# A change to a kernel

A Trainium2 kernel in raw Bass. Each change is traced through the code before it is run; then its result is given, and at the end why.

## The inputs

From the reference program:

~~~python
D_MODEL = 1024
BATCH = 1
SEQ = 512
DEPTH = 1
NSA_HEADS = 8
NSA_KV_HEADS = 2
NSA_HEAD_DIM = 64
NSA_GROUP = NSA_HEADS // NSA_KV_HEADS
NSA_WIDTH = NSA_HEADS * NSA_HEAD_DIM
CMP_BLOCK = 32
CMP_STRIDE = 16
SLC_BLOCK = 64
SLC_TOPK = 16
WINDOW = 512
Q_BLOCK = 128
FORCE_SCORE = 1e4
NEG_INF = -1e30
RWKV_HEADS = 8
RWKV_HEAD_DIM = 64
RWKV_WIDTH = RWKV_HEADS * RWKV_HEAD_DIM
DECAY_RANK = 64
ICLR_RANK = 64
VRES_RANK = 32
GATE_RANK = 128
LNX_EPS = 1e-5 * RWKV_HEAD_DIM
D_FF = 2816
CONV_WIDTH = 3
EPS = 1e-6
NSA_Q_COLS = NSA_WIDTH
NSA_KV_COLS = NSA_KV_HEADS * NSA_HEAD_DIM
NSA_GATE_COLS = NSA_HEADS * 3
RWKV_SPLITS = (RWKV_WIDTH, RWKV_WIDTH, RWKV_WIDTH, DECAY_RANK, ICLR_RANK, GATE_RANK)
RWKV_COLS = sum(RWKV_SPLITS)
MERGE_COLS = 2 * D_MODEL
IN_SPLITS = (NSA_Q_COLS, NSA_KV_COLS, NSA_KV_COLS, NSA_KV_COLS, NSA_KV_COLS, NSA_KV_COLS, NSA_KV_COLS, NSA_GATE_COLS, RWKV_COLS, MERGE_COLS)
IN_COLS = sum(IN_SPLITS)
DEPTH_2 = 2
N_MIXERS = 4
N_MOD = 9
def setup_inputs(seed=0):
    out = dict(first_inputs(seed))
    for name, value in second_inputs(seed + 1).items():
        if name != "x":
            out[name + "_2"] = value
    return out
def setup_inputs(seed=0):
    import zlib
    import numpy as np
    out = dict(_drawn_inputs(seed))
    spreads = {}
    factors = {'qk_gain': 5.349,
     'cmp_pe': 4.624,
     'rwkv_k_k': 5.445,
     'rwkv_ln_b': 8.0,
     'diff_lambda_2': 3.183,
     'diff_subln_g_2': 3.251}
    for name, (base, spread) in spreads.items():
        noise = np.random.default_rng([zlib.crc32(name.encode()), seed]).standard_normal(out[name].shape)
        drawn = base * np.exp(spread * noise) if base else spread * noise
        out[name] = __import__('jax').numpy.asarray(drawn.astype(out[name].dtype))
    for name, factor in factors.items():
        out[name] = (out[name] * factor).astype(out[name].dtype)
    return out
~~~

## The kernel

This version passes the check below. Parts that the changes do not touch are left out, as marked.

~~~python
from contextlib import ExitStack
import numpy as np
import concourse.bass as bass
from concourse import mybir
F32 = mybir.dt.float32
F32R = mybir.dt.float32r
I32 = mybir.dt.int32
ALU = mybir.AluOpType
ACT = mybir.ActivationFunctionType
AX = mybir.AxisListType
P = 128
S = 512
TT = S // P
D = 1024
KD = D // P
FF = 2816
KF = FF // P
DOWN = [(0, 8), (8, 7), (15, 7)]
SLOT = KD * P
LAG = 3
APART = 376
NSTAGE = 4
# ... lines 23 to 30 left out
NC = (S - CMP_BLOCK) // CMP_STRIDE + 1
# ... lines 32 to 93 left out
ROOTS = ((0, 5), (5, 8))
SQUARE_AT = {4 * h + 12: h for h in range(6)}
# ... lines 96 to 127 stand in the diff
    steps = []
    for G in range(NG):
# ... lines 130 to 141 stand in the diff
class Segment:
    def __init__(self, name, first, tile, shapes, tiles):
# ... lines 144 to 164 stand in the diff
            f = int(s.name[3:])
            for G in range(NG):
# ... lines 167 to 172 stand in the diff
    seg = plan_stream()
    place, load_of = plan_loads(seg)
    units = [(s, n) for s in seg.values() for n in range(len(s.shapes))]
    with ExitStack() as ctx:
        def sb(name, shape, dt=F32, on=ctx):
            return on.enter_context(nc.sbuf_tensor(name, shape, dt))
        def sem(name):
            return ctx.enter_context(nc.semaphore(name))
# ... lines 181 to 184 left out
        xT = sb("xT", [P, KD, S])
# ... lines 186 to 188 left out
        w_hi = sb("w_hi", [P, 2, SLOT], F32R)
        w_lo = sb("w_lo", [P, 2, SLOT], F32R)
# ... lines 191 to 195 left out
        if second_block:
# ... lines 197 to 201 left out
            gates = sb("gates", [P, 2, 3, KD])
# ... lines 203 to 216 left out
        psum = ctx.enter_context(nc.psum_tensor("psum", [P, 8, S], F32))
        tables = sem("tables")
# ... lines 219 to 224 left out
        lo_done = sem("lo_done")
        unit_done = sem("unit_done")
        x_ready = sem("x_ready")
# ... lines 228 to 293 left out
        st_prod = sem("st_prod")
# ... lines 295 to 297 left out
        st_s3_in = [sem("st_s3_in0"), sem("st_s3_in1")]
        st_s4_in = [sem("st_s4_in0"), sem("st_s4_in1")]
# ... lines 300 to 306 stand in the diff
        turned = sem("turned")
        out_copied = sem("out_copied")
# ... lines 309 to 370 left out
        _, hid_hi, hid_lo, s_buf, hid, taps = phase(
            ("apart_ffn", [P, APART], F32), ("hid_hi", [P, KF, S], F32R), ("hid_lo", [P, KF, S], F32R),
            ("s_buf", [P, 2, S], F32), ("hid", [P, 2, S], F32), ("taps", [P, 2, S], F32))
        _, dif_hi, dif_lo, w2_hi, w2_lo, hid2_hi, hid2_lo, hraw = phase(
            ("apart_st", [P, APART], F32), ("dif_hi", [P, 3, 4, HALF], F32R), ("dif_lo", [P, 3, 4, HALF], F32R),
            ("w2_hi", [P, 3, 4 * P], F32R), ("w2_lo", [P, 3, 4 * P], F32R), ("hid2_hi", [P, 4, 7, HALF], F32R),
            ("hid2_lo", [P, 4, 7, HALF], F32R), ("hraw", [P, 8, HALF], F32))
        _, hsum, _, hdif = phase(
            ("apart_sum", [P, APART + 2 * 12 * HALF + 6 * 4 * P + 7 * HALF], F32), ("hsum", [P, KD, S], F32),
            ("apart_dif", [P, 12 * HALF], F32), ("hdif", [P, 4, 4, HALF], F32))
        s_of = [norm_t[:].rearrange("p a (b n) -> p (a b) n", b=2), rexp[:].rearrange("p a t n -> p (a t n)").rearrange(
            "p (q n) -> p q n", q=4)]
        uq = c_act[:].rearrange("p (q n) -> p q n", q=4)
# ... lines 384 to 386 left out
        qk_hi, qk_lo, v_tok, PT, es, ovar, raw_v = phase(
            ("qk_hi", [P, 2 * KD, S], F32R), ("qk_lo", [P, 2 * KD, S], F32R), ("v_tok", [P, TT, D], F32),
            ("PT", [P, 2, TT, S], F32), ("es", [P, DIFF_HEADS * TT, 2], F32), ("ovar", [P, DIFF_HEADS * TT], F32),
            ("raw_v", [P, 2, S], F32))
# ... lines 391 to 419 left out
        NORM = {n: n for n in range(9)}
# ... lines 421 to 430 left out
        def before(f, steps):
            return steps * (f - 2)
        def step_of(f, name, G):
            return before(f, N_PE) + ST_PE.index((name, G)) + 1
        def split_of(f, name, G):
            return before(f, N_SPLIT) + ST_SPLIT.index((name, G)) + 1
        def ups_to(f, G):
            return before(f, len(UPS)) + UPS.index(G) + 1
        def x_halves(f, G, name):
# ... lines 440 to 459 stand in the diff
            if name in ("a", "b"):
                return stage[:, place[f, G, "ab".index(name)] % NSTAGE, 0:2 * n]
# ... lines 462 to 478 stand in the diff
            was = load_of[place_of - NSTAGE]
            if isinstance(was, int):
                eng.wait_ge(lo_done, was + 1)
            else:
                f, G, e = was
                eng.wait_ge(st_lo, split_of(f, "b" if e else "a", G))
        def source(c, i=0):
# ... lines 486 to 492 stand in the diff
                    k0 = DOWN[n % 3][0] * P
                    return w[n // 3, :, k0:k0 + kt * P]
# ... lines 495 to 501 left out
        def group_source(f, G):
            kind, at = GROUPS[G]
# ... lines 504 to 509 left out
        def _(sp):
# ... lines 511 to 514 left out
            def load(c, i=0):
                c, i = fixed(c, i)
                kt, cols = shape_of(c)
                at = place[c]
                if isinstance(i, int):
                    slot_free(sp, at)
                else:
                    sp.wait_ge(lo_done, c + 4 * i - NSTAGE + 1)
                sp.dma_start(stage[:, at % NSTAGE, 0:kt * cols], source(c, i)).then_inc(loaded[at % NSTAGE], 16)
            def load_group(f, G):
                n, w = group_kp(G) * P, group_source(f, G)
                for e in range(2):
                    q = place[f, G, e]
                    slot_free(sp, q)
                    sp.dma_start(stage[:, q % NSTAGE, 0:2 * n], w[:, 2 * n * e:2 * n * (e + 1)]).then_inc(loaded[q % NSTAGE], 16)
                if G >= 2:
                    sp.wait_ge(st_lo, split_of(f, "q", G - 2))
# ... lines 532 to 538 stand in the diff
                sp.dma_start(a22_buf[G % 2][:, 0:n], w[:, 4 * n:5 * n]).then_inc(st_a22[G % 2], 16)
            for s in seg.values():
                if s.name == "mix_in":
# ... lines 542 to 555 left out
                    for dst, src in ((low_up[:], "low_up"), (g_up[:], "g_up"), (rmask, "rmask"),
                                     (mask_in, "masks")):
                        sp.dma_start(dst, A[src]).then_inc(rw_in, 16)
                    for n in range(17, 27):
                        load(s.first + n)
                elif s.name.startswith("ffn"):
                    for n in range(4):
# ... lines 563 to 574 stand in the diff
                        load(s.first + n)
                    if s.name == "pool":
                        sp.wait_ge(unit_done, s.first)
                        sp.dma_start(band[:], A["band"]).then_inc(tables, 16)
# ... lines 579 to 584 left out
        def _(pool):
# ... lines 586 to 600 left out
            def gather(n_norm, k):
                if 1 <= k <= ADDS:
                    at = adds_before(n_norm) + k
                    pool.wait_ge(sq_done, KD * NORM[n_norm] + k + 1)
                    if k >= 2:
                        pool.wait_ge(acc_done, at - 1)
                    pool.tensor_tensor(sq_sum, sq(n_norm, 0) if k == 1 else sq_sum, sq(n_norm, k),
                                       ALU.add).then_inc(acc_done, 1)
# ... lines 609 to 681 left out
            def ffn(f, n_norm):
# ... lines 683 to 686 left out
                for G in range(NG):
                    sum_s4(f, G)
# ... lines 689 to 705 stand in the diff
                pool.wait_ge(raw_done, m + 1)
                if m >= 2:
# ... lines 708 to 719 left out
        def _(act):
            def hi(c, i=0):
                c, i = fixed(c, i)
                if c >= NU:
                    return
                kt, cols = shape_of(c)
                at = place[c]
# ... lines 727 to 735 stand in the diff
                at = KD * NORM[n_norm] + k
                act.wait_ge(x_ready, at + 1)
                if k >= 2 and n_norm in POOLED:
                    act.wait_ge(acc_done, adds_before(n_norm) + max(k - 2, 1))
                elif k >= 2:
                    act.wait_ge(ssq_done, sums_before(n_norm) + k - 1)
                act.activation(sq(n_norm, k), xT[:, k], ACT.Square).then_inc(sq_done, 1)
            def warm(func):
                if warm_count[0]:
                    act.wait_ge(warmed, warm_count[0])
                warm_count[0] += 1
                act.activation(warm_out[:], eps[:, 0:1], func).then_inc(warmed, 1)
# ... lines 748 to 796 left out
            def down(f, n_norm):
# ... lines 798 to 804 left out
            def ffn(f, n_norm):
                s = seg[f"ffn{f}"]
                c = s.first
                def part_hi(name, G):
                    if name in ("a", "b"):
                        q = place[f, G, "ab".index(name)]
                        act.wait_ge(loaded[q % NSTAGE], 16 * (q // NSTAGE + 1))
                        act.wait_ge((st_s1_in if name == "a" else st_s3_in)[G % 2],
                                    16 * (before(f, NG // 2) + G // 2 + 1))
                        if G:
                            act.wait_ge(st_prod, step_of(f, "P5" if name == "a" else "P7", G - 1))
                        else:
                            act.wait_ge(unit_done, ring_of(f, name) + 1)
                    elif name == "s2":
                        act.wait_ge(st_s2, before(f, NG) + G + 1)
                        if G:
                            act.wait_ge(st_prod, step_of(f, "P6", G - 1))
                    elif name == "s4":
                        act.wait_ge(st_s4_in[G % 2], 16 * (before(f, NG // 2) + G // 2 + 1))
                        if G:
                            act.wait_ge(st_prod, step_of(f, "P3", G - 1))
                    else:
                        act.wait_ge(st_a22[G % 2], 16 * (before(f, NG // 2) + G // 2 + 1))
                        if G:
                            act.wait_ge(st_prod, step_of(f, "P4", G - 1))
                    act.activation(w_part(0, name, group_kp(G)), raw_part(f, name, G), ACT.Copy).then_inc(st_hi, 1)
                def snap(name, G):
                    kind, p = GROUPS[G]
                    if name == "s1":
                        if p > 1:
                            if kind == "g":
# ... lines 836 to 842 stand in the diff
                    p = GROUPS[G][1]
                    sp_ = s_of[p % 2]
                    if name == "12":
                        act.wait_ge(st_row1, ups_to(f, G))
                        act.activation(sp_[:, 0:2], sp_[:, 0:2], ACT.Silu).then_inc(st_silu, 1)
                    elif name == "21":
                        act.wait_ge(st_prod, step_of(f, "P4", G))
                        act.activation(sp_[:, 3], beta(G), ACT.Silu, scale=-1.0).then_inc(st_silu, 1)
# ... lines 851 to 862 stand in the diff
                        dst, src = dif_hi[:, d], hdif[:, d]
                    else:
                        act.wait_ge(unit_done, c + 4)
                        dst, src = h_hi[:, 0:KD:2, HALF:S], hdif[:, 3]
                    act.activation(dst, src, ACT.Copy).then_inc(st_dhi, 1)
# ... lines 868 to 874 left out
                part_hi("a", 0)
                act.wait_ge(unit_done, c + 3)
# ... lines 877 to 919 stand in the diff
                    if n == 0:
                        warm(ACT.Sqrt)
                    hi(s.first + n + 2)
# ... lines 923 to 931 left out
            def plain(name):
# ... lines 933 to 1268 left out
        def _(dve):
            def lo(c, i=0):
                c, i = fixed(c, i)
                if c >= NU:
                    return
                kt, cols = shape_of(c)
                dve.wait_ge(hi_done, c + 4 * i + 1)
                dve.tensor_tensor(w_lo[:, c % 2, 0:kt * cols], stage[:, place[c] % NSTAGE, 0:kt * cols],
                                  w_hi[:, c % 2, 0:kt * cols].bitcast(F32), ALU.subtract).then_inc(lo_done, 1)
# ... lines 1278 to 1372 left out
                        dve.tensor_copy(modv[:].rearrange("p a b -> p (a b)")[:, bass.ds(MOD_AT["up1"] + 4 * i, 4)],
                                        mod_four[:]).then_inc(mod_put, 1)
# ... lines 1375 to 1392 left out
            def ffn(f, n_norm, layer, which):
                s = seg[f"ffn{f}"]
                c = s.first
                def part_lo(name, G):
                    kp = group_kp(G)
                    dve.wait_ge(st_hi, split_of(f, name, G))
                    dve.tensor_tensor(w_part(1, name, kp), raw_part(f, name, G), w_part(0, name, kp).bitcast(F32),
                                      ALU.subtract).then_inc(st_lo, 1)
# ... lines 1401 to 1408 left out
                def into_x(G, name):
                    dp, was = GROUPS[G][1][2], last_before(G)
# ... lines 1411 to 1419 left out
                    if name == "11" and was is not None:
                        x_rest(dve, f, was, "21")
                    if name == "22b":
                        dve.wait_ge(st_x, x_halves(f, G, "22a"))
# ... lines 1424 to 1435 stand in the diff
                def row1(G):
                    q, p = q_of(G), GROUPS[G][1]
                    dve.wait_ge(st_prod, step_of(f, "P3", G))
                    dve.wait_ge(st_snap, snap_of(f, "s6", G))
                    dve.tensor_tensor(q[:, 0:2].rearrange("p q n -> p (q n)"), both(G), q[:, 0:2].rearrange("p q n -> p (q n)"),
                                      ALU.add).then_inc(st_row1, 1)
# ... lines 1442 to 1450 stand in the diff
                    dve.wait_ge(st_snap, snap_of(f, "s5", G))
                    dve.tensor_tensor(q[:, 2], beta(G), q[:, 2], ALU.add).then_inc(st_c22, 1)
                def hid22(G):
# ... lines 1454 to 1489 stand in the diff
                    if d < 3:
                        dst, src, high = dif_lo[:, d], hdif[:, d], dif_hi[:, d]
                    else:
                        dst, src, high = h_lo[:, 0:KD:2, HALF:S], hdif[:, 3], h_hi[:, 0:KD:2, HALF:S]
                    dve.tensor_tensor(dst, src, high.bitcast(F32), ALU.subtract).then_inc(st_dlo, 1)
                def plain_hid(e):
                    dve.wait_ge(st_plain, before(f, 2) + e + 1)
# ... lines 1497 to 1503 stand in the diff
                b11, b12 = hsum[:, 0:KD:2, 0:HALF], hsum[:, 0:KD:2, HALF:S]
                b21, b22 = hsum[:, 1:KD:2, 0:HALF], hsum[:, 1:KD:2, HALF:S]
# ... lines 1506 to 1531 left out
                for G in range(NG + 1):
                    kind, at = GROUPS[G] if G < NG else ("", 0)
                    late, late_at = GROUPS[G - 1] if G else ("u", 0)
                    if G + 1 < NG:
# ... lines 1536 to 1566 stand in the diff
                        hid22(G)
                    if kind == "d":
# ... lines 1569 to 1579 stand in the diff
                    if n < KD - 1:
                        lo(s.first + n + 2)
# ... lines 1582 to 1587 left out
            def plain(name):
# ... lines 1589 to 1847 left out
                            step("A", dve.scalar_tensor_tensor(out=AR[:, :, 0, :], in0=tiles(tC[:]), scalar=-1.0,
                                                               in1=tiles(tD), op0=ALU.mult, op1=ALU.mult))
# ... lines 1850 to 1852 left out
                            step("B", dve.tensor_tensor(Bt[:], Bt[:], Kt[:], ALU.mult))
# ... lines 1854 to 2145 left out
        def _(pe):
# ... lines 2147 to 2220 left out
            def down(f, n_norm):
# ... lines 2222 to 2233 left out
            def ffn(f, n_norm):
                s = seg[f"ffn{f}"]
# ... lines 2236 to 2265 stand in the diff
                        pe.wait_ge(st_c22, ups_to(f, G))
                    elif name != "P3":
                        pe.wait_ge(st_snap, snap_of(f, {"P6": "s1", "P2": "s5", "P7": "s6"}[name], G))
                def strassen(name, G):
                    kp = group_kp(G)
                    pe.wait_ge(st_lo, split_of(f, PART_OF[name], G))
# ... lines 2272 to 2278 stand in the diff
                    wh, wl = [w_part(side, PART_OF[name], kp)[:, at:at + kp * P] for side in range(2)]
                    dst = gamma(G) if name in ("P5", "P3") else alpha(G) if name == "P2" else beta(G)
                    start, stop = name in ("P1", "P5"), name in ("P4", "P3")
                    for j in range(kp):
                        w, low = wh[:, j * P:(j + 1) * P], wl[:, j * P:(j + 1) * P]
# ... lines 2284 to 2287 left out
                    m.then_inc(st_prod, 1)
                first_units(s, n_norm)
                for j in (2, 3):
# ... lines 2291 to 2296 stand in the diff
                s = seg[name]
                for n in range(KD):
                    if n >= 4:
                        pe.wait_ge(x_ready, KD * NORM[n_norm] + n - 3)
# ... lines 2301 to 2896 left out
                        product(seg["attn_out"].first + n, 0, range(KD), (h_hi, h_lo), seg["attn_out"].tile + n, True, True)
# ... lines 2898 to 2935 left out
    for kind, tt in enumerate((0, 1, TT - 1)):
# ... lines 2937 to 2943 left out
def arrays_of(inputs):
# ... lines 2945 to 2960 left out
    downs = [x["ffn_down"][0], x["ffn_w_down_2"][0, 0], x["ffn_w_down_2"][0, 1], x["ffn_w_down_2"][1, 0],
             x["ffn_w_down_2"][1, 1]]
    for f in range(5):
        w = np.ascontiguousarray(ups[f].reshape(KD, P, 2, KF, P).transpose(3, 2, 1, 0, 4)).reshape(2 * KF, P, KD * P)
        if f < 2:
            a[f"up{f}"], a[f"down{f}"] = w, units_of(downs[f], KF)
            continue
# ... lines 2968 to 2973 stand in the diff
    qkv = units_of(x["diff_w_qkv_2"], KD)
    a["w_qkv"] = np.concatenate([qkv[8:16], qkv[0:8], qkv[16:24]])
# ... lines 2976 to 3007 left out
def kernel(**inputs):
# ... lines 3009 to 3012 left out
    A = {n: nc.dram_tensor(f"in_{n}", a.shape, mybir.dt.from_np(a.dtype), kind="ExternalInput").ap()
# ... lines 3014 to 3018 left out
~~~

## The check

Each version is built for the chip and then run in the instruction-level simulator with its race detector on. The run must end, and the outputs must be finite and agree with the reference within bounds. A version can fail by a data race, a semaphore race, a deadlock, NaN or inf, wrong values, a read of memory that it has not written, or a refusal by the build. The simulator fills memory that was never written with NaN and refuses most reads of bytes that still belong to an earlier tile. The race detector takes semaphore waits and drains, with what follows from them, as order. Queue order serves between TensorE's matmuls and transposes, except in the row-tile case below; on another engine it does not order a compute instruction's write after an earlier compute instruction's read, whatever the distance. It also counts as data races, when nothing orders them, two engines on one PSUM bank and 32-partition quadrant, reads included; two matmuls from different row tiles of one tiling mode into one bank and quadrant; and two Pool instructions in which different Q7 cores both read or both write the same 16 partitions, the cores being counted from each operand's start partition. A wait on an engine's compute instruction covers its earlier compute instructions. Most reads of SBUF or PSUM bytes last written under another tensor's name are refused, padding included.

## Change 1, to the kernel above

~~~diff
--- before.py
+++ after.py
@@ -96,32 +96,27 @@
 SUM_AT = {4 * h + 13: h for h in range(6)}
 VAR_AT = {4 * h + 14: h for h in range(5)}
 HALF = S // 2
-ROUNDS = [(0, 4), (4, 3)]
-CLOSING = [(7, 3, 0), (7, 3, 2), (10, 1, 0), (7, 4, 1), (10, 1, 2), (7, 4, 3)]
+ROUNDS = [(0, 4), (4, 3), (7, 3)]
+LAST = KF // 2 - 1
 FFN_NORM = {2: 4, 3: 5, 4: 7}
 def plan_groups():
     order = []
     for p0, n in ROUNDS:
-        for p in range(max(p0, 1), p0 + n):
-            order += [x for x in [("g", p), ("u", p)] if x not in order]
-        order.append(("g", p0 + n))
+        for p in range(max(p0, 1), p0 + n + 1):
+            order += [x for x in [("g", p), ("u", p)] if x not in order and x != ("u", p0 + n)]
+        if p0 + n == LAST:
+            order.append(("u", LAST))
         order += [("d", (p0, n, dp)) for dp in range(KD // 2)]
-    for p in range(7, KF // 2):
-        order += [x for x in [("g", p), ("u", p)] if x not in order]
-    return order + [("d", x) for x in CLOSING]
+    return order
 GROUPS = plan_groups()
 NG = len(GROUPS)
 def group_kp(G):
     kind, at = GROUPS[G]
     return at[1] if kind == "d" else KD // 2
-def closes(G):
-    p0, n, _ = GROUPS[G][1]
-    return p0 + n == KF // 2
 def last_before(G):
     return max([x for x in range(G) if GROUPS[x][0] == "d" and GROUPS[x][1][2] == GROUPS[G][1][2]], default=None)
 DOWNS = [G for G in range(NG) if GROUPS[G][0] == "d"]
-OPEN = [G for G in DOWNS if not closes(G)]
-ROWS = {n: [GROUPS[G][1] for G in DOWNS if GROUPS[G][1][1] == n] for n in (4, 3, 1)}
+ROWS = {n: [GROUPS[G][1] for G in DOWNS if GROUPS[G][1][1] == n] for n in (4, 3)}
 def slot_user(p):
     return max([G for G in DOWNS if GROUPS[G][1][0] <= p - 4 < GROUPS[G][1][0] + GROUPS[G][1][1]], default=None)
 def in_turn(first, late, last):
@@ -130,12 +125,13 @@
         steps += [(x, G - 1) if x in late else (x, G) for x in first if x not in late or G]
     return steps + [(x, NG - 1) for x in last]
 ST_PE = in_turn(["P1", "P5", "P3", "P6", "P4", "P2", "P7"], ("P3", "P4"), ["P3", "P4"])
-ST_SPLIT = in_turn(["a", "s2", "s4", "q", "b"], ("s4", "q"), ["s4", "q"])
+ST_SPLIT = in_turn(["a", "s2", "q", "s4", "b"], ("q", "s4"), ["q", "s4"])
 N_PE, N_SPLIT = len(ST_PE), len(ST_SPLIT)
 PART_OF = {"P1": "a", "P5": "a", "P3": "s4", "P6": "s2", "P4": "q", "P2": "b", "P7": "b"}
 DIFS = [0, 2, 1, 3]
 UPS = [G for G in range(NG) if GROUPS[G][0] != "d"]
 SNAPS = [(x, G) for G in UPS for x in ("s1", "s5", "s6")]
+HIDS = [(x, p) for p in range(LAST) for x in "AB"] + [("plain", LAST)]
 SILUS = [(x, p) for p in range(1, KF // 2) for x in ("22", "12", "21")]
 PT_STEP = S - P
 PT_N = PT_STEP * (TT - 1) + S
@@ -144,21 +140,23 @@
         self.name, self.first, self.tile, self.shapes, self.tiles = name, first, tile, shapes, tiles
 def plan_stream():
     up, down = [(KD, P)] * (2 * KF), [(n, P) for _, n in DOWN] * KD
-    four = [(KD, P)] * 4
+    ends = [(KD, P)] * 4 + [(4, P)] * 4
     order = [("mix_in", [(KD, P)] * 8 + [(KD, 24)] + [(KD, P)] * 16, 25),
              ("merge", [(KD, P), (KD, P), (4, P), (4, P)] * 8, 32),
              ("mix_out", [(KD, P)] * 8, 8), ("up0", up, 44), ("down0", down, 8),
-             ("up1", up, 44), ("down1", down, 8), ("pool", [(2, 2 * P)] * 4, 8), ("ffn2", four, 4), ("ffn3", four, 4),
-             ("qkv", [(KD, P)] * 24, 24), ("attn_out", [(KD, P)] * 8, 8), ("ffn4", four, 4)]
+             ("up1", up, 44), ("down1", down, 8), ("pool", [(2, 2 * P)] * 4, 8), ("ffn2", ends, 8), ("ffn3", ends, 8),
+             ("qkv", [(KD, P)] * 24, 24), ("attn_out", [(KD, P)] * 8, 8), ("ffn4", ends, 8)]
     segments, unit, tile = {}, 0, 0
     for name, shapes, tiles in order:
         segments[name] = Segment(name, unit, tile, shapes, tiles)
         unit, tile = unit + len(shapes), tile + tiles
     return segments
+def fronts(s):
+    return 4 if s.name.startswith("ffn") else len(s.shapes)
 def plan_loads(segments):
     place, of = {}, []
     for s in segments.values():
-        for n in range(len(s.shapes)):
+        for n in range(fronts(s)):
             place[s.first + n] = len(of)
             of.append(s.first + n)
         if s.name.startswith("ffn"):
@@ -167,6 +165,9 @@
                 for e in range(2):
                     place[f, G, e] = len(of)
                     of.append((f, G, e))
+        for n in range(fronts(s), len(s.shapes)):
+            place[s.first + n] = len(of)
+            of.append(s.first + n)
     return place, of
 def build(nc, A, out):
     first_block = second_block = True
@@ -300,7 +301,7 @@
         st_snap, st_silu = sem("st_snap"), sem("st_silu")
         st_row1, st_c22, st_mult = sem("st_row1"), sem("st_c22"), sem("st_mult")
         st_hid11, st_hid21 = sem("st_hid11"), sem("st_hid21")
-        st_x, st_rest = sem("st_x"), sem("st_rest")
+        st_x, st_rest, st_tail = sem("st_x"), sem("st_rest"), sem("st_tail")
         st_ht, st_hhi, st_hlo = sem("st_ht"), sem("st_hhi"), sem("st_hlo")
         st_plain = sem("st_plain")
         st_full, st_dif, st_dhi, st_dlo = sem("st_full"), sem("st_dif"), sem("st_dhi"), sem("st_dlo")
@@ -440,20 +441,19 @@
             return before(f, 4 * len(DOWNS)) + 4 * DOWNS.index(G) + ("11", "22a", "12", "22b").index(name) + 1
         def x_rest(eng, f, G, name):
             n = ("1", "21").index(name) + 1
-            if closes(G):
-                eng.wait_ge(x_ready, KD * NORM[FFN_NORM[f] + 1] + 2 * GROUPS[G][1][2] + n)
-            else:
-                eng.wait_ge(st_rest, before(f, 2 * len(OPEN)) + 2 * OPEN.index(G) + n)
+            eng.wait_ge(st_rest, before(f, 2 * len(DOWNS)) + 2 * DOWNS.index(G) + n)
         def silu_of(f, p, name):
             return before(f, len(SILUS)) + SILUS.index((name, p)) + 1
         def snap_of(f, name, G):
             return before(f, len(SNAPS)) + SNAPS.index((name, G)) + 1
+        def hid_of(f, name, p):
+            return before(f, len(HIDS)) + HIDS.index((name, p)) + 1
         def pairs_to(f, p):
             return before(f, KF // 2) + p + 1
         def w_part(side, name, kp):
             n, main, more = kp * P, (w_hi, w_lo)[side], (w2_hi, w2_lo)[side]
             if name in ("a", "b"):
-                return main[:, "ab".index(name), 0:2 * n]
+                return main[:, (seg["ffn2"].first + "ab".index(name)) % 2, 0:2 * n]
             return more[:, ("s4", "s2", "q").index(name), 0:n]
         def raw_part(f, name, G):
             n = group_kp(G) * P
@@ -462,17 +462,25 @@
             return (a22_buf if name == "q" else s2_buf)[G % 2][:, 0:n]
         def ring_of(f, name):
             s = seg[f"ffn{f}"]
-            return [c for c in range(s.first, s.first + 4) if c % 2 == "ab".index(name)][-1]
+            return s.first + 2 + "ab".index(name)
+        def hid_ready(p):
+            return [("plain", p)] if p == LAST else [("A", p), ("B", p)]
+        def hid_early(G):
+            late, p = GROUPS[G - 1] if G else ("u", 0)
+            return hid_ready(p) if late == "u" and G + 1 < NG and GROUPS[G + 1][0] == "d" and p != LAST else []
+        def hid_late(G):
+            late, p = GROUPS[G - 2] if G >= 2 else ("u", 0)
+            return hid_ready(p) if G >= 1 and late == "u" and not hid_early(G - 1) else []
         def banks_of(G):
-            return (0, 1) if G % 2 else (6, 7)
+            return ((6, 7), (0, 1), (2, 3))[G % 3]
         def beta(G):
             return psum[:, banks_of(G)[0], 0:HALF]
         def both(G):
             return psum[:, banks_of(G)[1], :]
         def gamma(G):
-            return both(G)[:, HALF:] if GROUPS[G][0] == "d" else both(G)[:, 0:HALF]
+            return both(G)[:, HALF:]
         def alpha(G):
-            return both(G)[:, 0:HALF] if GROUPS[G][0] == "d" else both(G)[:, HALF:]
+            return both(G)[:, 0:HALF]
         def slot_free(eng, place_of):
             if place_of < NSTAGE:
                 return
@@ -486,7 +494,7 @@
             s, n = units[c]
             kt, cols = s.shapes[n]
             if s.name.startswith("ffn"):
-                return A[f"four{s.name[3:]}"][n]
+                return A[f"four{s.name[3:]}"][n] if n < 4 else A[f"tail{s.name[3:]}"][n - 4]
             if s.name.startswith("up") or s.name.startswith("down"):
                 w = A[s.name]
                 if s.name.startswith("down"):
@@ -532,7 +540,6 @@
                 elif f > 2:
                     sp.wait_ge(st_lo, split_of(f - 1, "q", NG - 2 + G))
                 if f == 4 and G < 2:
-                    sp.wait_ge(st_prod, step_of(3, "P4", NG - 1))
                     sp.wait_ge(unit_done, seg["attn_out"].first + 1)
                 if f == 2 and G < 2:
                     sp.wait_ge(mod_done, 2 * MOD_TILES)
@@ -563,12 +570,14 @@
                         load(s.first + n)
                     for G in range(NG):
                         load_group(int(s.name[3:]), G)
+                    for n in range(4, 8):
+                        load(s.first + n)
                 elif s.name.startswith("up"):
                     repeat(sp, 0, KF // 2, lambda i: [load(s.first + j, i) for j in range(4)])
                 else:
                     for n in range(2 if s.name == "merge" else 0, len(s.shapes)):
                         if n == NSTAGE and s.name == "qkv":
-                            sp.wait_ge(st_prod, 2 * N_PE)
+                            sp.wait_ge(unit_done, s.first)
                             sp.dma_start(rope, A["rope"]).then_inc(tables, 16)
                         if s.name == "merge" and n == 2:
                             sp.wait_ge(rw_dve, upto(RW_DVE, ("o", PAIRS - 1)))
@@ -689,17 +698,15 @@
                     if G + 2 < NG:
                         sum_s1(f, G + 2)
                         sum_s3(f, G + 2)
-                    if G >= NG - 3:
-                        for k in range(2):
-                            gather(n_norm + 1, 2 * (G - NG + 3) + k)
-                gather(n_norm + 1, 6)
+                for k in range(KD):
+                    gather(n_norm + 1, k)
             gather_all(4)
             low_parts(4)
             ffn(2, 4)
             low_parts(5)
             ffn(3, 5)
             low_parts(6)
-            pool.wait_ge(st_prod, 2 * N_PE)
+            pool.wait_ge(unit_done, seg["qkv"].first)
             pool.memset(turned_raw, 0.0).then_inc(swap_zero, 1)
             pool.wait_ge(swap_zero, 1)
             for m in range(2 * KD):
@@ -727,9 +734,9 @@
                 act.wait_ge(loaded[at % NSTAGE], 16 * (at // NSTAGE + 1 + i))
                 if not (isinstance(i, int) and c < 2):
                     act.wait_ge(unit_done, c + 4 * i - 1)
-                for f in range(2, 4):
+                for f in FFN_NORM:
                     if isinstance(i, int) and c - seg[f"ffn{f}"].first in (4, 5):
-                        act.wait_ge(st_prod, step_of(f, "P7" if c % 2 else "P5", NG - 1))
+                        act.wait_ge(st_prod, step_of(f, ("P5", "P7")[c - seg[f"ffn{f}"].first - 4], NG - 1))
                 act.activation(w_hi[:, c % 2, 0:kt * cols], stage[:, at % NSTAGE, 0:kt * cols],
                                ACT.Copy).then_inc(hi_done, 1)
             def square(n_norm, k):
@@ -836,7 +843,7 @@
                                 act.wait_ge(st_hid21, pairs_to(f, p - 2))
                             else:
                                 act.wait_ge(st_mult, 2 * pairs_to(f, p - 1))
-                    dst = (s_of[p % 2] if kind == "g" else uq)[:, {"s1": 1, "s5": 2, "s6": 0}[name]]
+                    dst = (s_of[p % 2] if kind == "g" else uq)[:, {"s1": 0, "s5": 2, "s6": 1}[name]]
                     act.wait_ge(st_prod, step_of(f, {"s1": "P1", "s5": "P5", "s6": "P6"}[name], G))
                     act.activation(dst, gamma(G) if name == "s5" else beta(G), ACT.Copy).then_inc(st_snap, 1)
                 def silu(name, G):
@@ -851,12 +858,19 @@
                     else:
                         act.wait_ge(st_c22, ups_to(f, G))
                         act.activation(sp_[:, 2], sp_[:, 2], ACT.Silu, scale=-1.0).then_inc(st_silu, 1)
-                def hid_high(p):
-                    act.wait_ge(st_ht, 3 * pairs_to(f, p))
-                    if p >= 4:
+                def hid_high(name, p):
+                    slot_of = hid2_hi[:, p % 4]
+                    if name == "plain":
+                        act.wait_ge(st_mult, 2 * pairs_to(f, p))
+                        act.wait_ge(st_hid21, pairs_to(f, p))
+                        part = slice(0, 4)
+                    else:
+                        act.wait_ge(st_ht, before(f, 3 * LAST) + 3 * p + (2 if name == "A" else 3))
+                        part = slice(0, 5) if name == "A" else slice(5, 7)
+                    if p >= 4 and name != "B":
                         act.wait_ge(st_prod, step_of(f, "P4", slot_user(p)))
-                    act.activation(hid2_hi[:, p % 4].rearrange("p q n -> p (q n)"),
-                                   hraw[:, 1:8].rearrange("p q n -> p (q n)"), ACT.Copy).then_inc(st_hhi, 1)
+                    act.activation(slot_of[:, part].rearrange("p q n -> p (q n)"),
+                                   hraw[:, part].rearrange("p q n -> p (q n)"), ACT.Copy).then_inc(st_hhi, 1)
                 def dif_high(d):
                     act.wait_ge(st_dif, before(f, 4) + DIFS.index(d) + 1)
                     if d < 3:
@@ -877,43 +891,47 @@
                 act.activation(norm_t[:].rearrange("p a n -> p (a n)")[:, S:2 * S], bank(s.tile + 2), ACT.Silu).then_inc(st_plain, 1)
                 part_hi("s2", 0)
                 part_hi("b", 0)
-                for G in range(NG + 1):
-                    kind, at = GROUPS[G] if G < NG else ("", 0)
+                for G in range(NG):
+                    kind, at = GROUPS[G]
                     late, late_at = GROUPS[G - 1] if G else ("u", 0)
-                    final = G - (NG - 4)
                     if kind in ("g", "u"):
                         snap("s1", G)
+                    for x, p in hid_late(G):
+                        hid_high(x, p)
+                    if kind in ("g", "u"):
                         snap("s5", G)
                     if G + 1 < NG:
                         part_hi("a", G + 1)
-                    if late == "g":
-                        silu("22", G - 1)
-                        silu("12", G - 1)
+                    else:
+                        hi(c + 4)
                     if G == 0:
                         dif_high(3)
                     if kind in ("g", "u"):
                         snap("s6", G)
+                    if late == "g":
+                        silu("22", G - 1)
+                        silu("12", G - 1)
                     if G + 1 < NG:
                         part_hi("s2", G + 1)
-                    if final >= 1:
-                        square(n_norm + 1, 2 * final - 2)
-                    if G < NG:
-                        part_hi("s4", G)
                     if late == "g":
                         silu("21", G - 1)
-                    if final >= 1:
-                        square(n_norm + 1, 2 * final - 1)
-                    if G < NG:
-                        part_hi("q", G)
-                    if late == "u":
-                        hid_high(late_at)
+                    for x, p in hid_early(G):
+                        if x == "A":
+                            hid_high(x, p)
+                    part_hi("q", G)
+                    for x, p in hid_early(G):
+                        if x == "B":
+                            hid_high(x, p)
+                    part_hi("s4", G)
                     if G + 1 < NG:
                         part_hi("b", G + 1)
-                    if final == 0:
-                        warm(ACT.Sqrt)
-                    if G == NG - 1:
-                        hi(c + 4)
+                    else:
                         hi(c + 5)
+                warm(ACT.Sqrt)
+                for n in range(KD // 2):
+                    hi(c + 6 + n)
+                    square(n_norm + 1, 2 * n)
+                    square(n_norm + 1, 2 * n + 1)
             def mixed_out(name, n_norm, tiles=range(KD)):
                 s = seg[name]
                 for n in tiles:
@@ -1424,12 +1442,7 @@
                     if name == "1":
                         dve.wait_ge(st_x, x_halves(f, G, "12"))
                     ins = dve.scalar_tensor_tensor(out=dst, in0=src, scalar=by, in1=dst, op0=ALU.mult, op1=ALU.add)
-                    if name not in ("1", "21"):
-                        ins.then_inc(st_x, 1)
-                    elif closes(G):
-                        ins.then_inc(x_ready, 1)
-                    else:
-                        ins.then_inc(st_rest, 1)
+                    ins.then_inc(st_rest if name in ("1", "21") else st_x, 1)
                 def q_of(G):
                     kind, p = GROUPS[G]
                     return s_of[p % 2] if kind == "g" else uq
@@ -1442,9 +1455,9 @@
                     if GROUPS[G][0] == "u":
                         dve.wait_ge(st_row1, ups_to(f, G))
                         dve.wait_ge(st_silu, silu_of(f, p, "12"))
-                        if p >= 1:
-                            dve.wait_ge(st_hlo, pairs_to(f, p - 1))
-                        dve.tensor_tensor(hraw[:, 0:2], q[:, 0:2], s_of[p % 2][:, 0:2], ALU.mult).then_inc(st_mult, 1)
+                        dve.wait_ge(st_hlo, hid_of(f, "B", p - 1))
+                        dve.tensor_tensor(hraw[:, 0:2] if p == LAST else hraw[:, 0:8:7], q[:, 0:2], s_of[p % 2][:, 0:2],
+                                          ALU.mult).then_inc(st_mult, 1)
                 def c22(G):
                     q, p = q_of(G), GROUPS[G][1]
                     dve.wait_ge(st_prod, step_of(f, "P7", G))
@@ -1454,36 +1467,35 @@
                     p = GROUPS[G][1]
                     dve.wait_ge(st_c22, ups_to(f, G))
                     dve.wait_ge(st_silu, silu_of(f, p, "22"))
-                    dve.wait_ge(st_hlo, pairs_to(f, p - 1))
-                    dve.scalar_tensor_tensor(out=hraw[:, 2], in0=uq[:, 2], scalar=-1.0, in1=s_of[p % 2][:, 2], op0=ALU.mult,
+                    dve.wait_ge(st_hlo, hid_of(f, "B", p - 1))
+                    dve.scalar_tensor_tensor(out=hraw[:, 3 if p == LAST else 1], in0=uq[:, 2], scalar=-1.0, in1=s_of[p % 2][:, 2], op0=ALU.mult,
                                              op1=ALU.mult).then_inc(st_mult, 1)
                 def hid21(G):
                     p = GROUPS[G][1]
                     dve.wait_ge(st_prod, step_of(f, "P4", G))
                     dve.wait_ge(st_silu, silu_of(f, p, "21"))
-                    dve.scalar_tensor_tensor(out=hraw[:, 3], in0=beta(G), scalar=-1.0, in1=s_of[p % 2][:, 3], op0=ALU.mult,
+                    dve.scalar_tensor_tensor(out=hraw[:, 2 if p == LAST else 5], in0=beta(G), scalar=-1.0, in1=s_of[p % 2][:, 3], op0=ALU.mult,
                                              op1=ALU.mult).then_inc(st_hid21, 1)
                 def hid_dif(p):
-                    at = 3 * pairs_to(f, p) - 3
                     dve.wait_ge(st_mult, 2 * pairs_to(f, p))
                     if p == 0:
                         dve.wait_ge(st_hid11, before(f, 1) + 1)
-                    dve.tensor_tensor(hraw[:, 4:6], hraw[:, 1:3], hraw[:, 0:1].to_broadcast([P, 2, HALF]),
+                    dve.tensor_tensor(hraw[:, 2:4], hraw[:, 0:2], hraw[:, 7:8].to_broadcast([P, 2, HALF]),
                                       ALU.subtract).then_inc(st_ht, 1)
-                    dve.wait_ge(st_ht, at + 1)
-                    dve.scalar_tensor_tensor(out=hraw[:, 6], in0=hraw[:, 4], scalar=-1.0, in1=hraw[:, 2], op0=ALU.mult,
+                    dve.wait_ge(st_ht, before(f, 3 * LAST) + 3 * p + 1)
+                    dve.scalar_tensor_tensor(out=hraw[:, 4], in0=hraw[:, 2], scalar=-1.0, in1=hraw[:, 1], op0=ALU.mult,
                                              op1=ALU.subtract).then_inc(st_ht, 1)
                 def hid_dif4(p):
-                    at = 3 * pairs_to(f, p) - 3
-                    dve.wait_ge(st_ht, at + 2)
+                    dve.wait_ge(st_ht, before(f, 3 * LAST) + 3 * p + 2)
                     dve.wait_ge(st_hid21, pairs_to(f, p))
-                    dve.scalar_tensor_tensor(out=hraw[:, 7], in0=hraw[:, 6], scalar=-1.0, in1=hraw[:, 3], op0=ALU.mult,
+                    dve.scalar_tensor_tensor(out=hraw[:, 6], in0=hraw[:, 4], scalar=-1.0, in1=hraw[:, 5], op0=ALU.mult,
                                              op1=ALU.subtract).then_inc(st_ht, 1)
-                def hid_low(p):
-                    dve.wait_ge(st_hhi, pairs_to(f, p))
-                    dve.tensor_tensor(hid2_lo[:, p % 4].rearrange("p q n -> p (q n)"),
-                                      hraw[:, 1:8].rearrange("p q n -> p (q n)"),
-                                      hid2_hi[:, p % 4].rearrange("p q n -> p (q n)").bitcast(F32),
+                def hid_low(name, p):
+                    part = {"plain": slice(0, 4), "A": slice(0, 5), "B": slice(5, 7)}[name]
+                    dve.wait_ge(st_hhi, hid_of(f, name, p))
+                    dve.tensor_tensor(hid2_lo[:, p % 4, part].rearrange("p q n -> p (q n)"),
+                                      hraw[:, part].rearrange("p q n -> p (q n)"),
+                                      hid2_hi[:, p % 4, part].rearrange("p q n -> p (q n)").bitcast(F32),
                                       ALU.subtract).then_inc(st_hlo, 1)
                 def dif_low(d):
                     dve.wait_ge(st_dhi, before(f, 4) + DIFS.index(d) + 1)
@@ -1497,7 +1509,7 @@
                     dve.wait_ge(unit_done, c + 2 * e + 2)
                     half = norm_t[:].rearrange("p a n -> p (a n)")[:, e * S:(e + 1) * S]
                     src = bank(s.tile + 2 * e + 1)
-                    low, high = ((1, 0), (3, 2))[e]
+                    low, high = ((0, 7), (5, 1))[e]
                     dve.tensor_tensor(hraw[:, high], half[:, HALF:S], src[:, HALF:S], ALU.mult).then_inc(st_mult, 1)
                     a = dve.tensor_tensor(hraw[:, low], half[:, 0:HALF], src[:, 0:HALF], ALU.mult)
                     a.then_inc(st_hid21 if e else st_hid11, 1)
@@ -1536,31 +1548,42 @@
                         sum_s2(G + 1)
                     if kind == "d":
                         into_x(G, "11")
+                    for x, p in hid_late(G):
+                        hid_low(x, p)
+                    if kind == "d":
                         into_x(G, "22a")
                     if G + 1 < NG:
                         part_lo("a", G + 1)
+                    elif G < NG:
+                        lo(c + 4)
                     if G and late in ("g", "u"):
                         row1(G - 1)
                     if late == "d":
                         into_x(G - 1, "1")
-                    if late == "u":
+                    if late == "u" and late_at < LAST:
                         hid_dif(late_at)
+                    if kind == "d":
+                        into_x(G, "12")
                     if G + 1 < NG:
                         part_lo("s2", G + 1)
                     if G == 0:
                         dif_low(3)
-                    if kind == "d":
-                        into_x(G, "12")
-                    if G < NG:
-                        part_lo("s4", G)
-                    if late == "u":
-                        if G:
-                            hid21(G - 1)
+                    if G and late == "u":
+                        hid21(G - 1)
+                    if late == "u" and late_at < LAST:
                         hid_dif4(late_at)
                     if late == "d":
                         into_x(G - 1, "21")
+                    for x, p in hid_early(G):
+                        if x == "A":
+                            hid_low(x, p)
                     if G < NG:
                         part_lo("q", G)
+                    for x, p in hid_early(G):
+                        if x == "B":
+                            hid_low(x, p)
+                    if G < NG:
+                        part_lo("s4", G)
                     if kind in ("g", "u"):
                         c22(G)
                     if kind == "u":
@@ -1569,11 +1592,19 @@
                         into_x(G, "22b")
                     if G + 1 < NG:
                         part_lo("b", G + 1)
-                    if late == "u":
-                        hid_low(late_at)
-                    if G == NG - 1:
-                        lo(c + 4)
+                    elif G < NG:
                         lo(c + 5)
+                for n in range(KD):
+                    if n % 2:
+                        dve.wait_ge(unit_done, c + 4 + n // 2 + 1)
+                    else:
+                        dve.wait_ge(st_tail, before(f, KD // 2) + n // 2 + 1)
+                    x_rest(dve, f, DOWNS[-4 + n // 2], ("1", "21")[n % 2])
+                    dve.scalar_tensor_tensor(out=xT[:, n], in0=psum[:, banks_of(NG + n // 2)[n % 2], :],
+                                             scalar=gates[:, layer, which, n:n + 1], in1=xT[:, n],
+                                             op0=ALU.mult, op1=ALU.add).then_inc(x_ready, 1)
+                    if n % 2:
+                        lo(c + 6 + n // 2)
             def mixed_out(name, gate, tiles=range(KD)):
                 s = seg[name]
                 for n in tiles:
@@ -2236,30 +2267,32 @@
                 def operand(name, G, side, j):
                     kind, at = GROUPS[G]
                     if kind == "d":
-                        q = ("P1", "P3", "P2", "P5", "P7", "P6", "P4").index(name)
+                        q = ("P1", "P3", "P5", "P7", "P6", "P2", "P4").index(name)
                         return (hid2_hi, hid2_lo)[side][:, (at[0] + j) % 4, q]
                     if name in ("P5", "P6", "P7"):
                         return (dif_hi, dif_lo)[side][:, int(name[1]) - 5, j]
                     k, half = {"P1": (0, 0), "P2": (1, 0), "P3": (1, 1), "P4": (0, 1)}[name]
                     return (h_hi, h_lo)[side][:, 2 * j + k, half * HALF:(half + 1) * HALF]
                 def bank_free(name, G):
-                    kind, was = GROUPS[G][0], GROUPS[G - 2][0] if G >= 2 else ""
+                    kind, was = GROUPS[G][0], GROUPS[G - 3] if G >= 3 else ("", 0)
                     if name == "P1":
-                        if was == "g":
-                            pe.wait_ge(st_silu, silu_of(f, GROUPS[G - 2][1], "21"))
-                        elif was == "u":
-                            pe.wait_ge(st_hid21, pairs_to(f, GROUPS[G - 2][1]))
-                        elif was == "d":
-                            x_rest(pe, f, G - 2, "21")
+                        if was[0] == "g":
+                            pe.wait_ge(st_silu, silu_of(f, was[1], "21"))
+                        elif was[0] == "u":
+                            pe.wait_ge(st_hid21, pairs_to(f, was[1]))
+                        elif was[0] == "d":
+                            x_rest(pe, f, G - 3, "21")
                         elif G == 1:
                             pe.wait_ge(st_hid21, pairs_to(f, 0))
+                        elif G == 2:
+                            pe.wait_ge(st_hid11, before(f, 1) + 1)
                     elif name == "P5":
-                        if was == "d":
-                            x_rest(pe, f, G - 2, "1")
-                        elif was:
-                            pe.wait_ge(st_row1, ups_to(f, G - 2))
-                        elif G == 1:
-                            pe.wait_ge(st_plain, before(f, 2) + 1)
+                        if was[0] == "d":
+                            x_rest(pe, f, G - 3, "1")
+                        elif was[0]:
+                            pe.wait_ge(st_row1, ups_to(f, G - 3))
+                        elif G:
+                            pe.wait_ge(st_plain, before(f, 2) + G)
                     elif kind == "d" and name != "P3":
                         pe.wait_ge(st_x, x_halves(f, G, {"P6": "11", "P2": "22a", "P7": "12", "P4": "22b"}[name]))
                     elif name == "P4":
@@ -2272,7 +2305,7 @@
                     bank_free(name, G)
                     if GROUPS[G][0] == "d":
                         p0, n, _ = GROUPS[G][1]
-                        pe.wait_ge(st_hlo, pairs_to(f, p0 + n - 1))
+                        pe.wait_ge(st_hlo, hid_of(f, "B" if name in ("P2", "P4") else "A", p0 + n - 1))
                     elif name in ("P4", "P5", "P6", "P7"):
                         pe.wait_ge(st_dlo, before(f, 4) + {"P5": 1, "P6": 2, "P7": 3, "P4": 4}[name])
                     at = kp * P if name in ("P5", "P7") else 0
@@ -2291,6 +2324,24 @@
                     product(s.first + j, 0, range(KD), (h_hi, h_lo), s.tile + j, True, True)
                 for name, G in ST_PE:
                     strassen(name, G)
+                for n in range(KD):
+                    u = s.first + 4 + n // 2
+                    pe.wait_ge(lo_done, u + 1)
+                    if n == 0:
+                        pe.wait_ge(st_hlo, hid_of(f, "plain", LAST))
+                    if n < 6:
+                        x_rest(pe, f, NG - 3 + n // 2, ("21", "1")[n % 2])
+                    else:
+                        pe.wait_ge(x_ready, KD * NORM[n_norm + 1] + n - 5)
+                    dst = psum[:, banks_of(NG + n // 2)[n % 2], :]
+                    for k in range(2):
+                        at = (2 * (n % 2) + k) * P
+                        w, low = w_hi[:, u % 2, at:at + P], w_lo[:, u % 2, at:at + P]
+                        high, rest = [x[:, LAST % 4, 2 * k:2 * k + 2].rearrange("p q n -> p (q n)") for x in (hid2_hi, hid2_lo)]
+                        pe.matmul(dst, w, high, start=k == 0, stop=False)
+                        pe.matmul(dst, w, rest, start=False, stop=False)
+                        m = pe.matmul(dst, low, high, start=False, stop=k == 1)
+                    m.then_inc(unit_done if n % 2 else st_tail, 1)
                 for n in range(KD):
                     sum_squares(n_norm + 1, n)
             def mixed_out(name, n_norm, operands):
@@ -2968,6 +3019,8 @@
         a[f"four{f}"] = w[0:4]
         a[f"up{f}"] = np.stack([quarters(ups[f], 0, KD // 2, half * (KF // 2) + p)
                                 for p in range(1, KF // 2) for half in range(2)])
+        tail = downs[f][2 * LAST * P:].reshape(2, P, KD // 2, 2, P).transpose(2, 1, 3, 0, 4)
+        a[f"tail{f}"] = tail.reshape(KD // 2, P, 4 * P)
         for n, groups in ROWS.items():
             a[f"down{f}_{n}"] = np.stack([quarters(downs[f], *at) for at in groups])
     a["pool_w"] = x["pool_w_2"].reshape(4, 2, P, 2 * P).transpose(0, 2, 1, 3).reshape(4, P, 4 * P)
~~~

### Trace

1. The hunks in order:
 - 96: three ROUNDS and LAST=10; `CLOSING`, `closes` and `OPEN` go.
 - 130: q before s4, and HIDS.
 - 144, 167: each ffn gets four tail units of 4x128, 8 tiles, loaded after the groups.
 - 300: `st_tail`.
 - 440, 462: `x_rest` always on `st_rest`; `w_part` parity; three bank pairs; gamma and alpha fixed.
 - 486 to 563: tail source, the `st_prod` wait before ffn4's a22 loads removed, tail loads, rope wait.
 - 689: gathers after the loop; memset wait.
 - 727: `hi` guards.
 - 836 to 877: snaps, hid parts A/B/plain, ACT loop.
 - 1424 to 1569: DVE into_x, the hraw layout, loop order, tail update of xT.
 - 2236 to 2291: operand order, bank_free, tail matmuls.
 - 2968: `tail{f}` arrays.

2. Groups. Round 1 gives g1,u1,g2,u2,g3,u3,g4 and d (indices 0-10). Round 2 gives u4..g7 (11-16) and d 17-20. Round 3 gives u7,g8,u8,g9,u9,g10,u10 (21-27) and d 28-31. NG=32 is even, so the `NG // 2` parity counts hold.

3. Do eight tiles per ffn shift the banks of `first_units`? Starts were 177, 181 and 217; they become 177, 185 and 225. The old waits tie tile+0 to bank 1 and tile+3 to bank 0, which is tile mod 4. All starts remain 1 mod 4.

4. The new pair (2,3) at G=2. Bank 2 holds tile+1, read by `plain_hid(0)`; P1 waits `st_hid11` +1, its last reader. Bank 3 holds tile+2, read by the second plain Silu; P5 waits `st_plain` + 2. G=1 keeps hid21 and `st_plain` +1. From G=3, P1 waits silu 21, hid21 or rest "21" of G-3, and P5 waits row1 or "1" of G-3. Each is the last reader of its bank.

5. Bank sharing within a group. P6 waits s1, P2 waits s5, P7 waits s6, and P4 waits c22. P3(G) is issued after P2(G), so s5 is over. P5's start clears the bits of the whole bank in `both`; P2 then overwrites alpha where the bit is clear, and P3 adds to gamma.

6. Does the layout agree? q0 is s1 + alpha (11) and q1 is s6 + gamma (12). `hraw[:, 0:8:7]` puts 11 in slot 0 and 12 in slot 7; 22 goes to 1 and 21 to 5. The old differences 4,5 = (h1,h2)-h0 become 2,3 = (h0,h1)-h7; old 6 becomes 4, old 7 becomes 6. Operand order P1,P3,P5,P7,P6,P2,P4 gives 0..6, matching the old slots. Plain pair 0 uses low 0, high 7, low 5, high 1, also consistent.

7. LAST: slots 0,1 are 11,12, slot 2 is 21, slot 3 is 22. The tail reads `2 * k:2 * k + 2`, 512 tokens of ff tile 20+k. The array starts at row 2560 and is laid out (dp, P, e, k, P); `at = (2 * (n % 2) + k) * P` selects it. `hid_high("plain")` waits st_mult and hid21, and P4 of slot_user(10)=20 frees slot 2. Round 3 reads slots 3,0,1, so there is no clash.

8. When are the hid parts made? p=0: late at G=1. u1 (index 1): late at G=3. u3 (5): early at G=6, before d at 7. u6 (15): early at 16. u9 (25): late at 27, before d at 28. u10 (27): early is excluded at 28, so late at 29. HIDS is A0,B0,...,plain, the same order. Row1 of u2 at trip 4 waits B1, issued at trip 3; row1 of u1 at trip 2 waits B0, issued at trip 1. No cycle.

9. Can trip 6 block? ACT does A, q, B, s4; DVE does A, q, B, s4. A needs st_ht 3*3+2 from `hid_dif(3)`. B needs hid21(5), which needs P4(5); PE reaches that after P6(6), whose s1 snap and s2 parts were earlier. It drains.

10. ST_SPLIT: a, s2, q(G-1), s4(G-1), b matches both loops; trip 31 ends with q31, s4 31. The a22 reload waits on q(G-2), which formerly followed s4(G-2). Would `sum_s4` read a22_buf? That body is left out; no visible line has it do so, so no fault is claimed.

11. hraw overwrites. hid22 and row1 wait B(p-1), so ACT and DVE reads of the previous pair are finished. hid21 comes later on DVE behind such waits. st_ht totals 30 per f, as `3 * LAST`.

12. Weight ring. ffn starts differ by 8 or 40 units, so parity is constant and `w_part` a is slot c%2. `hi(c+4)` waits P5(31), `hi(c+5)` waits P7(31); `hi(c+6)` waits unit_done c+5, the user of c+4. The ACT tail issues c+6..c+9, including the next segment's first two; DVE does the same, and c>=NU returns. `ring_of` gives c+2 and c+3, the right parity.

13. Tail loads at place-4 find (30,0),(30,1),(31,0),(31,1), whose lo parts are issued. Next segment loads wait lo_done of the tails. Rope and the memset now wait `unit_done` >= qkv.first, which covers the tail's hid2 reads.

14. Tail banks: NG+0 is (2,3), then (6,7), (0,1), (2,3). n=0..5 wait "21" or "1" of G=29,30,31, each with those same banks. n=6,7 wait x_ready +1 and +2, the reads of n=0,1. The first matmul has start, later ones not; 512 columns fill one bank.

15. Cycle in the tail? PE n=2 needs lo(c+5), done at trip 31. n=4 needs lo(c+6), after DVE n=1, whose input is tail n=1. ACT hi(c+6) waits that same unit. Squares 0,1 wait x_ready 1,2, which DVE gives. unit_done totals c+8, st_tail 4, x_ready 8.

16. xT: DVE waits `st_rest` of the last d with that dp, 1 for the even tile, 21 for the odd; 22b was issued earlier. Pool gather 7 is new, but `1 <= k <= ADDS` filters it, since the old calls ended at 6. The bank of `sum_squares` is in left out lines.

17. Next ffn: hsum overlies hid2 slots 1-3, but it follows x_ready 8, hence unit_done of the tail.

18. No fault followed to an end. The riskiest access is the tail matmul into (2,3) at n=0,1, closed by `x_rest(pe, f, NG - 3 + n // 2, ...)`; the remaining doubt lies in unprinted waits that may have leaned on q following s4. The forecast is that it passes.

Verdict before the run: it passes the check (chance of passing: 80 in 100).

### Result

The version passed the check. It also gave the right result on a Trainium2 chip.

## Why change 1 passed

A near version failed with a data race:

~~~text
RaceCondition: Single-core race (core 0)
WRITE(PT) without proper synchronization with prior op READ(hid2_lo) which is PE instruction #12775, but this WRITE is only synchronized with PE instructions through #12755. The current op is SDMA packets on HWDGE queue of SP (qSPDynamicHW) engines 0,1,2,3,4,5,6,7,8,9,10,11,12,13,14,15 (#436 on engine 0).
Prior Instruction I-26093 :  PE Matmult out=[dt.float32@psum_set+1536:[[4096, 128], [1, 512]]] in=[dt.float32r@hid2_lo_set+3584:[[7168, 128], [1, 512]], dt.float32r@w_hi_set+256:[[2048, 128], [1, 128]]] start_tensor_calc=False stop_tensor_calc=False tile_size=(128, 128) tile_position=(0, 0) 
[cut]
~~~

From that version to this one:

~~~diff
--- before.py
+++ after.py
@@ -541,5 +541,4 @@
                     sp.wait_ge(st_lo, split_of(f - 1, "q", NG - 2 + G))
                 if f == 4 and G < 2:
-                    sp.wait_ge(st_prod, step_of(3, "P4", NG - 1))
                     sp.wait_ge(unit_done, seg["attn_out"].first + 1)
                 if f == 2 and G < 2:
@@ -579,5 +578,5 @@
                     for n in range(2 if s.name == "merge" else 0, len(s.shapes)):
                         if n == NSTAGE and s.name == "qkv":
-                            sp.wait_ge(st_prod, 2 * N_PE)
+                            sp.wait_ge(unit_done, s.first)
                             sp.dma_start(rope, A["rope"]).then_inc(tables, 16)
                         if s.name == "merge" and n == 2:
@@ -708,5 +707,5 @@
             ffn(3, 5)
             low_parts(6)
-            pool.wait_ge(st_prod, 2 * N_PE)
+            pool.wait_ge(unit_done, seg["qkv"].first)
             pool.memset(turned_raw, 0.0).then_inc(swap_zero, 1)
             pool.wait_ge(swap_zero, 1)
~~~

Most fragile was memory that the qkv phase reuses. The change adds matmuls on `hid2_hi` and `hid2_lo` after the last Strassen product, and these raise `st_tail` or `unit_done`, never `st_prod`.

The near version kept `sp.wait_ge(st_prod, 2 * N_PE)`, 448 at 32 groups, before the rope load. That count is complete before the tail starts. Its message names an SP DMA writing PT against a PE read of `hid2_lo_set+3584` into `psum_set+1536` with `w_hi_set+256`: slot 2, bank 3, weight slot 0. That is tail tile n=7, k=0 of ffn3, the 44th of 48 tail matmuls. SP was ordered only through the 24th, by way of the last tail unit's `lo_done`, which DVE issues after n=3. 44 - 24 = 20 matches #12775 - #12755. That the DMA is the rope load is likely, since the place of `rope` is not printed.

`sp.wait_ge(unit_done, s.first)` closes it: tile 7's last matmul brings `unit_done` to qkv.first, and a wait on it covers the earlier matmuls. The Pool memset of `turned_raw` gets the same wait.

The rule, that a reused buffer's write needs a semaphore wait or a drain, or what follows from them, to cover another engine's last read, comes from the check and the message.

The trace in hindsight. The forecast was right. Step 13 decided it: `unit_done` >= qkv.first "covers the tail's hid2 reads". Step 18, however, ranked the tail writes to banks (2,3) as riskiest, while the near run failed on the hid2 reads that step 13 closed in one sentence. Steps 3 and 4 infer the bank map from old waits, step 10 leaves `sum_s4` open, and step 16 guesses the value of `ADDS`; those lines are left out. The pass settles that none of these breaks the checked run, and the separate chip run gave right values.

To carry over. When a phase gains late reads signalled on another semaphore, recheck each wait that guards reuse of that memory by the next phase: it must count the new last reader, not the old one.
